# A change to a kernel

A Trainium2 kernel in raw Bass. Each change is traced through the code before it is run; then its result is given, and at the end why.

## The inputs

From the reference program:

~~~python
D_MODEL = 1024
BATCH = 1
SEQ = 256
DEPTH = 2
HEAD_DIM = 64
BRANCH_WIDTH = 256
N_HEADS_A = 4
IDX_HEADS = 4
IDX_DIM = 32
TOPK_MAX = 256
N_GROUPS_B = 4
GROUP_DIM_B = 64
CHUNK = 128
N_HEADS_C = 4
CONV_WIDTH = 3
Q_BLOCK = 128
ROPE_THETA = 10000.0
N_BRANCH = 4
N_EXPERT_GROUPS = 4
EXPERTS_PER_GROUP = 8
N_EXPERTS = N_EXPERT_GROUPS * EXPERTS_PER_GROUP
TOPK_IN_GROUP = 2
D_EXPERT = 256
MOE_BLOCK = 128
EPS = 1e-6
SPLIT_SIZES = (BRANCH_WIDTH, BRANCH_WIDTH, BRANCH_WIDTH,
               IDX_HEADS * IDX_DIM, IDX_DIM, IDX_HEADS,
               BRANCH_WIDTH, BRANCH_WIDTH,
               BRANCH_WIDTH, BRANCH_WIDTH, BRANCH_WIDTH,
               BRANCH_WIDTH, BRANCH_WIDTH, BRANCH_WIDTH,
               N_BRANCH * D_MODEL)
W_IN_COLS = sum(SPLIT_SIZES)
kernel_name = 'hybrid_gated_mixer_hmoe'
_drawn_inputs = setup_inputs
def setup_inputs(seed: int = 0) -> dict:
    key = jax.random.key(seed)
    ks = jax.random.split(key, 19)
    def nrm(k, shape, fan):
        return jax.random.normal(k, shape, jnp.float32) * fan ** -0.5
    def noise(k, shape, s):
        return jax.random.normal(k, shape, jnp.float32) * s
    return {
        'x': jax.random.normal(ks[0], (BATCH, SEQ, D_MODEL), jnp.float32),
        'positions': jnp.broadcast_to(jnp.arange(SEQ, dtype=jnp.int32), (BATCH, SEQ)),
        'norm1_g': 1.0 + noise(ks[1], (DEPTH, D_MODEL), 0.02),
        'w_in': nrm(ks[2], (DEPTH, D_MODEL, W_IN_COLS), D_MODEL),
        'sgu_ln_g': 1.0 + noise(ks[3], (DEPTH, BRANCH_WIDTH), 0.02),
        'sgu_ln_b': noise(ks[4], (DEPTH, BRANCH_WIDTH), 0.02),
        'w_spatial': nrm(ks[5], (DEPTH, N_GROUPS_B, CHUNK, CHUNK), CHUNK),
        'b_spatial': 1.0 + noise(ks[6], (DEPTH, N_GROUPS_B, CHUNK), 0.1),
        'conv_w': nrm(ks[7], (DEPTH, CONV_WIDTH, BRANCH_WIDTH), CONV_WIDTH),
        'w_branch': nrm(ks[8], (DEPTH, N_BRANCH, BRANCH_WIDTH, D_MODEL), BRANCH_WIDTH),
        'w_out': nrm(ks[9], (DEPTH, D_MODEL, D_MODEL), D_MODEL),
        'norm2_g': 1.0 + noise(ks[10], (DEPTH, D_MODEL), 0.02),
        'w_router_group': nrm(ks[11], (DEPTH, D_MODEL, N_EXPERT_GROUPS), D_MODEL),
        'b_router_group': noise(ks[12], (DEPTH, N_EXPERT_GROUPS), 0.01),
        'w_router_expert': nrm(ks[13], (DEPTH, D_MODEL, N_EXPERTS), D_MODEL),
        'b_router_expert': noise(ks[14], (DEPTH, N_EXPERTS), 0.01),
        'w_exp_gate': nrm(ks[15], (DEPTH, N_EXPERTS, D_MODEL, D_EXPERT), D_MODEL),
        'w_exp_up': nrm(ks[16], (DEPTH, N_EXPERTS, D_MODEL, D_EXPERT), D_MODEL),
        'w_exp_down': nrm(ks[17], (DEPTH, N_EXPERTS, D_EXPERT, D_MODEL), D_EXPERT),
        'norm_f_g': 1.0 + noise(ks[18], (D_MODEL,), 0.02),
    }
def setup_inputs(seed=0):
    import zlib
    import numpy as np
    out = dict(_drawn_inputs(seed))
    spreads = {}
    factors = {'sgu_ln_g': 3.628, 'sgu_ln_b': 3.573, 'b_router_group': 4.051, 'norm_f_g': 2.908}
    for name, (base, spread) in spreads.items():
        noise = np.random.default_rng([zlib.crc32(name.encode()), seed]).standard_normal(out[name].shape)
        drawn = base * np.exp(spread * noise) if base else spread * noise
        out[name] = __import__('jax').numpy.asarray(drawn.astype(out[name].dtype))
    for name, factor in factors.items():
        out[name] = (out[name] * factor).astype(out[name].dtype)
    return out
~~~

## The kernel

This version passes the check below. Parts that the changes do not touch are left out, as marked.

~~~python
import math
from contextlib import ExitStack
import numpy as np
import concourse.bass as bass
from concourse import mybir
F32 = mybir.dt.float32
F32R = mybir.dt.float32r
I32 = mybir.dt.int32
ACT = mybir.ActivationFunctionType
ALU = mybir.AluOpType
AX = mybir.AxisListType
D = 1024
T = 256
DEPTH = 2
P = 128
TT = T // P
C = D // P
BW = 256
# ... lines 19 to 22 left out
NE, NG, EG = 32, 4, 8
# ... lines 24 to 27 left out
MASKED = -1.0e30
# ... lines 29 to 37 left out
MIXER_UNITS = [("in", b[0], b[1], h)
# ... lines 39 to 47 left out
MRING = 9
UNIT = 2048
HALF = UNIT // 2
SPLITS = 4
GE = 4
GROUPS = NE // GE
# ... lines 54 to 60 stand in the diff
ACC = (7, 4, 3, 6)
# ... lines 62 to 71 stand in the diff
for _e in range(RD + 1, NE):
    if _e + 2 < NE:
        NEXT_LOADS.append(("gu", _e + 2))
    NEXT_LOADS.append(("d", _e))
def down_name(e, l):
    return DOWNS[l][(e - 1) % RD] if e else "first"
PG2, PBS, PCW, PBR = 0, C, C + 4, C + 10
NSMALL = PBR + NG + NE
PER_LAYER = dict(
# ... lines 81 to 83 left out
    conv_y=1, ln_var=1, ln_root=1, vn_dve=1, vn_done=1, sgu_mm=1, yb_done=1, yT_mm=2, yT_hi_out=4, yT_lo_out=4,
    la_mm=2, la_max=2, la_exp=2, gate_prod=8, gate_sum=6, mid_mm=2, wide_mm=4, x_mid=3,
    route_mm=2, gmax=1, gexp=1, emax=1, eexp=1, member_ok=1,
    rank_mm=1, passes_ok=1,
    pick_ok=GROUPS, wpick_ok=GROUPS, gath_mm=2 * GROUPS, gath_out=2 * GROUPS, scat_T=GROUPS, scatT_out=GROUPS,
    gu_mm=NE, silu_out=NE, hid_out=NE, hid_T=NE, hidT_out=NE, down_mm=NE, y_act=NE, y_dve=NE,
    scat_mm=4 * GROUPS - 4, x_add=4 * GROUPS, tile_mm=2)
def build(nc, x_in, positions, norm1_g, w_in, sgu_ln_g, sgu_ln_b, w_spatial, b_spatial, conv_w, w_branch,
          w_out, norm2_g, w_rg, b_rg, w_re, b_re, w_eg, w_eu, w_ed, norm_f_g, out):
    ctx = ExitStack()
    with ctx:
        def sb(name, shape, dt=F32):
            return ctx.enter_context(nc.sbuf_tensor(name, shape, dt))
        def over(name, shape, words):
            return nc.alloc_sbuf_tensor_at(name, shape, F32R, offset=arena + 4 * words)
        arena = (nc.sbuf_base + 31) // 32 * 32
        LATE = 12 * UNIT
# ... lines 101 to 107 stand in the diff
        hT_lo = over("hT_lo", [P, C, T], LATE + 5 * UNIT)
        yT_hi = over("yT_hi", [P, 2, 2, T], LATE + 6 * UNIT)
        yT_lo = over("yT_lo", [P, 2, 2, T], LATE + 6 * UNIT + HALF)
        hT = late[:, 4 * UNIT:5 * UNIT].rearrange("p (c t) -> p c t", c=C)
        x = sb("x", [P, TT, D])
        wide = sb("wide", [P, TT, D])
        qkr = sb("qkr", [P, TT, 512])
        first_down = sb("first_down", [P, UNIT])
        tmpP = first_down[:, 0:HALF].rearrange("p (t n) -> p t n", t=TT)
        idx = sb("idx", [P, TT, 256])
        br = sb("br", [P, 2, TT, 512])
# ... lines 119 to 134 stand in the diff
        slot_no = sb("slot_no", [P, SLOTS])
        slot_cur = sb("slot_cur", [P, SLOTS])
        slots_on = sb("slots_on", [P, SLOTS])
        desc = sb("desc", [P, EG])
        limits = sb("limits", [P, MAXPASS])
        eps_t = sb("eps_t", [P, 1])
        scal = sb("scal", [P, 64])
        g_rows = wide[0:2 * DEPTH * C, 1, 0:P]
        gT = sb("gT", [P, 2 * DEPTH * C])
        ir_bc = y_ab[:, 0, 0:T]
        npass = sb("npass", [1, 1], I32)
        bn = sb("bn", [P, TT, 6])
        wt = sb("wt", [P, TT, NE])
        rankm = sb("rankm", [P, TT, NE])
        def att(k):
            return ring[:, (MRING * 2 + k) * HALF:(MRING * 2 + k + 1) * HALF]
        qkT_a = att(0).rearrange("p (m t) -> p m t", m=4)
        zc = att(1).rearrange("p (h s) -> p h s", h=NH)
        sc = att(2).rearrange("p (h s) -> p h s", h=NH)
        pT = att(3).rearrange("p (b h q) -> p b h q", b=2, h=NH)
        uv = att(4).rearrange("p (t n) -> p t n", t=TT)
        vi = att(5)[:, 0:TT * 420].rearrange("p (t n) -> p t n", t=TT)
# ... lines 157 to 159 left out
        score_of = (mb[:, 0:P], mb[:, P:])
# ... lines 161 to 164 left out
        diag = mb[:, 0:T].rearrange("p (t s) -> p t s", t=TT)
        pick = idx[:, :, 0:P]
        wpick = idx[:, :, P:2 * P]
        hG = [b_.rearrange("p (c s) -> p c s", c=C) for b_ in
              (qkr[:, :, :].rearrange("p a n -> p (a n)"), yy[:, :, :, :].rearrange("p a t n -> p (a t n)"))]
        y_slots = [tmpP[:, :, :].rearrange("p a n -> p (a n)"), vl[:, :, :, :].rearrange("p a t n -> p (a t n)")]
        scat_r = qkr[:, :, :].rearrange("p a (i n) -> p (a i) n", i=2).rearrange("p i (t s) -> p i t s", t=TT)
        y_r = vl[:, :, :, :].rearrange("p a t n -> p (a t) n")
        brf = br[:, :, :, :].rearrange("p a b n -> p (a b n)")
        scatT = wr[:, :, :].rearrange("p c e -> p (c e)")[:, 0:2 * P].rearrange("p (t s) -> p t s", t=TT)
# ... lines 175 to 185 stand in the diff
            return ctx.enter_context(nc.semaphore(name))
# ... lines 187 to 193 stand in the diff
        layer_loaded, gain_loaded = sem("layer_loaded"), sem("gain_loaded")
        router_loaded, last_half = sem("router_loaded"), sem("last_half")
        out_stored, x_out = sem("out_stored"), sem("x_out")
        out_act, out_dve, gained = sem("out_act"), sem("out_dve"), sem("gained")
        tab, dve_c, pool_c = sem("tab"), sem("dve_c"), sem("pool_c")
        squares, root, inv_rms = sem("squares"), sem("root"), sem("inv_rms")
        hi_done, lo_done, half_used, xn_act = (
            sem("hi_done"), sem("lo_done"), sem("half_used"), sem("xn_act"))
        tr_out, diag_ok, ir_mm, gain_mm, gain_out = (
            sem("tr_out"), sem("diag_ok"), sem("ir_mm"), sem("gain_mm"), sem("gain_out"))
        xT_mm, xT_hi, xT_lo, ws_T = (
            sem("xT_mm"), sem("xT_hi"), sem("xT_lo"), sem("ws_T"))
        ws_ready, block_out, rot_i, rot_a, idx_T = (
            sem("ws_ready"), sem("block_out"), sem("rot_i"), sem("rot_a"), sem("idx_T"))
        idx_out, rel_mm, rel_out, qk_T, qk_out = (
            sem("idx_out"), sem("rel_mm"), sem("rel_out"), sem("qk_T"), sem("qk_out"))
        zc_mm, zc_out, zabs, zln, zarg = (
            sem("zc_mm"), sem("zc_out"), sem("zabs"), sem("zln"), sem("zarg"))
        zexp, pT_mm, pT_out, pv_mm, y_out = (
            sem("zexp"), sem("pT_mm"), sem("pT_out"), sem("pv_mm"), sem("y_out"))
        conv_y, ln_var, ln_root, vn_dve, vn_done = (
            sem("conv_y"), sem("ln_var"), sem("ln_root"), sem("vn_dve"), sem("vn_done"))
        sgu_mm, yb_done, yT_mm, yT_hi_out, yT_lo_out = (
            sem("sgu_mm"), sem("yb_done"), sem("yT_mm"), sem("yT_hi_out"), sem("yT_lo_out"))
        la_mm, la_max, la_exp, gate_prod, gate_sum = (
            sem("la_mm"), sem("la_max"), sem("la_exp"), sem("gate_prod"), sem("gate_sum"))
# ... lines 220 to 226 stand in the diff
        scat_T, scatT_out, gu_mm, silu_out = (
            sem("scat_T"), sem("scatT_out"), sem("gu_mm"), sem("silu_out"))
        hid_out, hid_T, hidT_out, down_mm = (
            sem("hid_out"), sem("hid_T"), sem("hidT_out"), sem("down_mm"))
        y_act, y_dve, scat_mm, x_add = sem("y_act"), sem("y_dve"), sem("scat_mm"), sem("x_add")
        tile_mm = [sem(f"tile_mm{q}") for q in range(4)]
        half_loaded = sem("half_loaded")
        x_slot, x_diff, x_pick, x_wpick, x_gath, x_hG = (
            sem("x_slot"), sem("x_diff"), sem("x_pick"), sem("x_wpick"), sem("x_gath"), sem("x_hG"))
        x_wT, x_scatT, x_load, x_gu, x_silu, x_hid = (
            sem("x_wT"), sem("x_scatT"), sem("x_load"), sem("x_gu"), sem("x_silu"), sem("x_hid"))
        x_end = sem("x_end")
        x_hT, x_hidT, x_dn, x_y, x_sc, x_sum = (
            sem("x_hT"), sem("x_hidT"), sem("x_dn"), sem("x_y"), sem("x_sc"), sem("x_sum"))
        def layer_count(layer):
            return lambda s_, v: (s_, PER_LAYER[s_.name] * layer + v)
        w_in_v = w_in.rearrange("l (c p) n -> l p c n", c=C)
        w_br_v = w_branch.rearrange("l b (k p) n -> l b p k n", p=P)
        w_out_v = w_out.rearrange("l (c p) n -> l p c n", p=P)
        w_eg_v = w_eg.rearrange("l e (p c) f -> (l e) p c f", c=C)
        w_eu_v = w_eu.rearrange("l e (p c) f -> (l e) p c f", c=C)
        w_ed_v = w_ed.rearrange("l e (p k) d -> (l e) p k d", k=2)
        def slot(s):
            return ring[:, s * UNIT:(s + 1) * UNIT]
# ... lines 251 to 261 left out
        def raw_half(v, l):
            s = stage(v // 2, l)
            return half_view(ring[:, s * UNIT + (v % 2) * HALF:s * UNIT + (v % 2 + 1) * HALF], v)
        def load_mixer_unit(sp, u, l):
            kind = MIXER_UNITS[u]
            s = stage(u, l)
            if kind[0] == "in":
                _, c0, n, h = kind
                dst = slot(s).rearrange("p (k n) -> p k n", k=4)[:, :, 0:n]
                src = w_in_v[l][:, 4 * h:4 * h + 4, c0:c0 + n]
            elif kind[0] == "branch":
                dst = slot(s).rearrange("p (k n) -> p k n", k=2)
                src = w_br_v[l][kind[1]]
            else:
                dst = slot(s).rearrange("p (k n) -> p k n", k=2)
                src = w_out_v[l][:, 2 * kind[1]:2 * kind[1] + 2, :]
            sp.dma_start(dst, src).then_inc(st_loaded[s], 16)
        AT = {"att": MRING * UNIT}
        AT.update({s_: s_ * UNIT for s_ in range(MRING)})
        LATE_AT = {"split": 0, "lo0": 2 * UNIT, "lo1": 3 * UNIT, "hT0": 4 * UNIT, "hT1": 5 * UNIT, "yT": 6 * UNIT}
        def pair_slot(e, l):
            name = PAIRS[l][e % RP]
            if name == "new":
                return new_pair[:]
            if name in LATE_AT:
                return late[:, LATE_AT[name]:LATE_AT[name] + 2 * UNIT]
            return ring[:, AT[name]:AT[name] + 2 * UNIT]
        def down_slot(e, l):
            name = down_name(e, l)
# ... lines 291 to 293 left out
                return brf
            if name in LATE_AT:
                return late[:, LATE_AT[name]:LATE_AT[name] + UNIT]
# ... lines 297 to 303 stand in the diff
            k = (e - 1) % RD
            return (d_loaded[k], 16 * (l * len(range(k + 1, NE, RD)) + (e - 1) // RD + 1))
        def gu_bank(e):
            return 2 if e >= NE - 2 else 2 + e % 2
# ... lines 308 to 311 left out
        def load_unit_halves(sp, u, l):
            _, c0, n, h = MIXER_UNITS[u]
            s = stage(u, l)
            for j, loaded in enumerate((half_loaded, st_loaded[s])):
# ... lines 316 to 326 stand in the diff
            for k in range(2):
                sp.dma_start(down_slot(NE - 1, l)[:, D * k:D * k + D], w_ed_v[l * NE + NE - 1][:, k, :])\
                    .then_inc(halves[k], 16)
# ... lines 330 to 332 left out
        x_pair, x_down = ring[:, MRING * UNIT:(MRING + 2) * UNIT], ring[:, (MRING + 2) * UNIT:]
        inv_freq = (ROPE_THETA ** (-np.arange(0, HD, 2) / HD)).astype(np.float32)
        SMALL_LOADS = 3 + 3 * DEPTH
# ... lines 336 to 338 left out
        xg = ring[:, UNIT:2 * UNIT].rearrange("p (t d) -> p t d", t=TT)
# ... lines 340 to 366 left out
        def g1_col(l, c):
            return gT[:, C * l + c:C * l + c + 1]
        def g2_col(l, c):
            return gT[:, C * (DEPTH + l) + c:C * (DEPTH + l) + c + 1]
# ... lines 371 to 374 left out
        xp = [x[:, t, :].rearrange("p (q c) -> p c q", c=C) for t in range(TT)]
        xnp = [wide[:, t, :].rearrange("p (c q) -> p c q", c=C) for t in range(TT)]
        def bank(b, n=1):
            return ps[:, b, :] if n == 1 else ps[:, b:b + n, :]
        with nc.Block() as whole:
            @whole.tensor
            def _(pe):
                pe.wait_ge(pool_c, 2)
# ... lines 383 to 387 left out
                for l in range(DEPTH):
# ... lines 389 to 408 left out
                    def in_half(v, use, layout="natural", between=None):
# ... lines 410 to 414 left out
                        begin, end = chunks[0][0] == 0, chunks[-1][0] == C - 1
# ... lines 416 to 422 left out
                        elif layout == "transposed":
# ... lines 424 to 659 left out
                    def router_logits(t, q):
                        pe.wait_ge(*(L(xT_lo, 10), L(xT_lo, 11), L(xT_lo, 12), L(xT_lo, 13))[2 * t + q])
                        for c in range(4 * q, 4 * q + 4):
                            ins = mm(ps[:, t, 0:NG + NE], hT[:, c, P * t:P * t + P], wr[:, c, :],
                                     start=(c == 0), stop=(c == C - 1), skip_group_check=True)
# ... lines 665 to 690 left out
                    m0, m1 = member[:, 0:1, :], member[:, 1:2, :]
                    mm(ps[:, 2, 0:64], incl_T[:], member[:], start=True, stop=False, skip_group_check=True)
# ... lines 693 to 697 left out
                    def gather(g, dst_done):
                        for b in range(2):
# ... lines 700 to 702 left out
                                    ins = mm(ps[:, b, P * c:P * c + P], wide[:, t, P * cc:P * cc + P],
                                             pick[:, t, :], start=(t == 0), stop=(t == TT - 1),
                                             skip_group_check=True)
# ... lines 706 to 712 stand in the diff
                            for j in range(4):
                                ins = mm(ps[32 * j:32 * j + 32, b, 0:P], hg[:, c, SLOTS * i:SLOTS * i + SLOTS],
                                         w[:, :, c, 64 * j:64 * j + 64], start=(c == 0), stop=(c == C - 1))
                        ins.then_inc(done, 1)
# ... lines 717 to 741 left out
                    def gate_up_expert(e):
                        pe.wait_ge(*gu_loads(e, l))
                        if e % GE == 0:
                            pe.wait_ge(*L(gath_out, 2 * (e // GE) + 1))
                        if e == NE - 2:
# ... lines 747 to 753 stand in the diff
                            pe.wait_ge(last_half, 16 * (l + 1))
                        else:
                            pe.wait_ge(*d_loads(e, l))
# ... lines 757 to 763 left out
                    def wpick_by_tiles():
                        pe.wait_ge(*L(wpick_ok, GROUPS))
                        pe.wait_ge(*L(hid_out, LASTG + 1))
                        for i in range(GE):
# ... lines 768 to 774 left out
                    def scatter_expert(e):
# ... lines 776 to 781 left out
                        for t in range(TT):
                            for q in range(4):
                                ins = mm(ps[:, ACC[q], 256 * t:256 * t + 256], scat_r[32 * q:32 * q + 32, i, t, :],
                                         y_r[32 * q:32 * q + 32, i, :], start=(i == 0 and t == 0), stop=(i == GE - 1),
                                         skip_group_check=True)
                                if i == GE - 1:
                                    ins.then_inc(tile_mm[q], 1)
                    def scatter_group(g, banks):
                        pe.wait_ge(*L(scatT_out, g + 1))
                        pe.wait_ge(*L(y_act, GE * g + GE))
                        pe.wait_ge(*L(y_dve, GE * g + GE))
# ... lines 793 to 811 left out
                    for e in range(NE):
                        g, i = e // GE, e % GE
# ... lines 814 to 831 left out
                        if e == NE // 2:
                            pe.wait_ge(*L(passes_ok, 1))
# ... lines 834 to 841 left out
                def extra_pass():
                    n = pe.snap(extra)
                    pe.wait_ge(x_pick, n + 1)
                    gather(0, x_gath)
                    pe.wait_ge(x_wpick, n + 1)
                    wpick_transposes(x_wT)
# ... lines 848 to 854 stand in the diff
                                     ident[0:SLOTS, 0:SLOTS], start=True, stop=True)
                        ins.then_inc(x_hT, 1)
# ... lines 857 to 868 left out
                for l in range(DEPTH):
# ... lines 870 to 879 left out
            def _(sp):
# ... lines 881 to 887 left out
                for l in range(DEPTH):
                    L = layer_count(l)
                    for u in range(MRING, NU):
# ... lines 891 to 897 stand in the diff
                            sp.wait_ge(*L(pv_mm, 2))
                            sp.wait_ge(*L(vn_done, 1))
                        elif name == "br":
# ... lines 901 to 906 stand in the diff
                            sp.wait_ge(*L(half_used, 2 * NU - 4))
                        elif name == "lo0" or (name == "split" and kind == "g"):
                            sp.wait_ge(*L(half_used, 2 * NU - 2))
                        elif name in ("split", "lo1"):
                            sp.wait_ge(*L(half_used, 2 * NU))
                        elif name == "hT0":
                            sp.wait_ge(*L(route_mm, TT))
                        else:
                            sp.wait_ge(*L(lo_done, 2 * last_unit(name + (kind == "u"), l) + 2))
                        if kind == "d":
                            load_down(sp, e, l)
                        else:
                            load_gate_or_up(sp, "gu".index(kind), e, l)
                    for kind, e in NEXT_LOADS:
                        if kind == "gu":
                            sp.wait_ge(*L(gu_mm, e - RP + 1))
# ... lines 923 to 929 left out
                    if l + 1 < DEPTH:
                        for u in range(MRING):
                            s_ = stage(u, l + 1)
                            if s_ in DOWNS[l]:
                                last = max(e for e in range(NE) if down_name(e, l) == s_)
                                sp.wait_ge(*L(down_mm, last + 1))
                            else:
                                last = max(e for e in range(NE) if PAIRS[l][e % RP] == s_ - s_ % 2)
                                sp.wait_ge(*L(gu_mm, last + 1))
                            (load_unit_halves if u < 1 else load_mixer_unit)(sp, u, l + 1)
                    sp.wait_ge(*L(passes_ok, 1))
                    most = sp.value_load(npass[0:1, 0:1], min_val=1, max_val=MAXPASS)
                    def extra_pass(g):
                        n = sp.snap(extra)
                        for i in range(GE):
                            sp.wait_ge(x_dn, 4 * n + i + 1)
                            for part, src in enumerate((w_eg_v, w_eu_v)):
                                sp.dma_start(x_pair[:, part * UNIT:(part + 1) * UNIT]
                                             .rearrange("p (c f) -> p c f", c=C),
                                             src[l * NE + g * GE + i]).then_inc(x_load, 16)
                            sp.dma_start(x_down.rearrange("p (k d) -> p k d", k=2), w_ed_v[l * NE + g * GE + i])\
                                .then_inc(x_load, 16)
                        sp.reg_add(extra, extra, 1)
                    with sp.If(most > 1):
                        sp.wait_ge(*L(gu_mm, NE))
# ... lines 955 to 958 left out
                sp.wait_ge(*L(gu_mm, max(e for e in range(NE) if PAIRS[DEPTH - 1][e % RP] == 0) + 1))
# ... lines 960 to 969 left out
            def _(act):
                act.dma_start(pos_i[:], positions[0].rearrange("(t p) -> p t", p=P),
                              allow_slow_non_contiguous=True).then_inc(pos_loaded, 16)
                for k, src in enumerate((norm1_g, norm2_g)):
                    act.dma_start(g_rows[DEPTH * C * k:DEPTH * C * (k + 1), :],
# ... lines 975 to 977 left out
                act.wait_ge(pool_c, 1)
                preload_sqrt()
                act.wait_ge(gain_mm, 1)
                nc.scalar.activation(gT[:], ps[:, 1, 0:2 * DEPTH * C], ACT.Copy).then_inc(gain_out, 1)
                for l in range(DEPTH):
# ... lines 983 to 1182 left out
                    A(rt[:, 0:8], rt[:, 8:16], ACT.Exp).then_inc(gexp, 1)
                    act.wait_ge(*L(emax, 1))
                    A(rt[:, 16:32], rt[:, 64:80], ACT.Exp).then_inc(eexp, 1)
                    def silu_of(e):
                        act.wait_ge(*L(gu_mm, e + 1))
                        A(silu[:, e % 2, :], ps[:, gu_bank(e), 0:64], ACT.Silu).then_inc(silu_out, 1)
# ... lines 1189 to 1194 left out
                    for e in range(NE):
                        g, i = e // GE, e % GE
# ... lines 1197 to 1215 left out
                        if e == NE // 2:
                            act.wait_ge(*L(passes_ok, 1))
                            most = act.value_load(npass[0:1, 0:1], min_val=1, max_val=MAXPASS)
                    def extra_pass():
# ... lines 1220 to 1222 left out
                        for i in range(GE):
                            act.wait_ge(x_gu, 4 * n + i + 1)
# ... lines 1225 to 1228 left out
                    if l + 1 < DEPTH:
                        act.wait_ge(*L(gu_mm, NE))
# ... lines 1231 to 1239 left out
                for t in range(TT):
                    act.wait_ge(*layer_count(DEPTH - 1)(x_add, 4 * (GROUPS - 1) + 2 * t + 2))
                    square_of_x(t)
                root_of_mean(act, 2 * DEPTH)
                act.wait_ge(gained, 1)
                act.wait_ge(inv_rms, 2 * DEPTH + 1)
# ... lines 1246 to 1252 left out
            def _(pool):
                for i in range(HD // 2):
                    nc.gpsimd.memset(freq[:, i:i + 1], float(inv_freq[i]))
                for i in range(EG):
                    nc.gpsimd.memset(desc[:, i:i + 1], float(EG - i))
                nc.gpsimd.memset(eps_t[:], EPS)
# ... lines 1259 to 1266 stand in the diff
                               allow_small_or_imprecise_dtypes=True)
                nc.gpsimd.affine_select(out=ident[:], in_=ones[:], compare_op=ALU.is_equal, fill=0.0, base=0,
# ... lines 1269 to 1278 stand in the diff
                    ins.then_inc(pool_c, 1)
                    return n[0]
                def small_load(at, src, layers=slice(0, DEPTH)):
# ... lines 1282 to 1284 left out
                def layer_load(layer):
                    for k, src in enumerate((sgu_ln_g, sgu_ln_b)):
                        pool.dma_start(lnp[:, k, :], src[layer].rearrange("(o n) -> o n", o=1)
                                       .broadcast_to([P, BW])).then_inc(layer_loaded, 16)
                    pool.dma_start(ws, w_spatial[layer].rearrange("g t s -> t g s")).then_inc(layer_loaded, 16)
                def router_load(layer):
                    pool.dma_start(wr[:, :, 0:NG], w_rg[layer].rearrange("(c p) e -> p c e", c=C))\
                        .then_inc(router_loaded, 16)
                    pool.dma_start(wr[:, :, NG:], w_re[layer].rearrange("(c p) e -> p c e", c=C))\
# ... lines 1294 to 1300 left out
                for l in range(DEPTH):
                    L = layer_count(l)
                    if l > 0:
                        last = layer_count(l - 1)
                        pool.wait_ge(*last(down_mm, max(e for e in range(NE) if down_name(e, l - 1) == "lo0") + 1))
# ... lines 1306 to 1315 left out
                    for t in range(TT):
# ... lines 1317 to 1327 left out
                        pool.wait_ge(pool_c, k)
# ... lines 1329 to 1337 left out
                    for t in range(TT):
# ... lines 1339 to 1348 left out
                        pool.wait_ge(pool_c, k)
# ... lines 1350 to 1352 left out
                    if l == 0:
                        for layer_no in range(DEPTH):
# ... lines 1355 to 1358 left out
                        small_load(PG2, norm2_g.rearrange("l (p c) -> p l c", c=C))
                        small_load(PBR, b_rg.rearrange("(o l) e -> o l e", o=1).broadcast_to([P, DEPTH, NG]))
                        small_load(PBR + NG, b_re.rearrange("(o l) e -> o l e", o=1).broadcast_to([P, DEPTH, NE]))
                    pool.wait_ge(layer_loaded, 16 * 3 * (l + 1))
                    pool.wait_ge(*L(vn_dve, 1))
                    k = link(nc.gpsimd.tensor_tensor(vn[:], vn[:], lnp[:, 0:1, :].broadcast_to([P, TT, BW]),
                                                     ALU.mult))
                    pool.wait_ge(pool_c, k)
                    nc.gpsimd.tensor_tensor(vn[:], vn[:], lnp[:, 1:2, :].broadcast_to([P, TT, BW]), ALU.add)\
# ... lines 1368 to 1375 left out
                    def by_slot(ap):
                        return ap.rearrange("p (i s) -> p i s", i=GE)
                    def by_expert(ap):
                        return ap.rearrange("p (i o) -> p i o", o=1).broadcast_to([P, GE, SLOTS])
                    pool.wait_ge(*L(passes_ok, 1))
                    for g in range(GROUPS):
                        pool.wait_ge(*L(pick_ok, g + 1))
                        if g >= 1:
                            pool.wait_ge(*L(scat_T, g))
                        for t in range(TT):
# ... lines 1386 to 1391 stand in the diff
                        pool.wait_ge(x_slot, pool.snap(writes))
                        for t in range(TT):
                            ins = nc.gpsimd.tensor_tensor(by_slot(pick[:, t, :]),
                                                          by_expert(rankm[:, t, bass.ds(g * GE, GE)]),
                                                          slot_cur[:].rearrange("p (o s) -> p o s", o=1)
                                                          .broadcast_to([P, GE, SLOTS]), ALU.subtract)
                        ins.then_inc(x_diff, 1)
                        pool.wait_ge(x_pick, n + 1)
                        for t in range(TT):
                            ins = nc.gpsimd.tensor_tensor(by_slot(wpick[:, t, :]), by_slot(pick[:, t, :]),
                                                          by_expert(wt[:, t, bass.ds(g * GE, GE)]), ALU.mult)
# ... lines 1403 to 1415 left out
            def _(dve):
                V = nc.vector
                n = [0]
                def link(ins):
                    n[0] += 1
                    ins.then_inc(dve_c, 1)
                    dve.wait_ge(dve_c, n[0])
# ... lines 1423 to 1425 left out
                dve.wait_ge(pool_c, 1)
# ... lines 1427 to 1439 left out
                link(nc.vector.tensor_scalar(turn, red, math.pi, 2 * math.pi, ALU.is_gt, ALU.mult))
# ... lines 1441 to 1458 left out
                for l in range(DEPTH):
# ... lines 1460 to 1556 left out
                    def ln_stats():
                        dve.wait_ge(*L(block_out, 6))
                        for t in range(TT):
                            link(V.bn_stats(bn[:, t, :], uv[:, t, BW:]))
# ... lines 1561 to 1563 left out
                    def ln_apply():
# ... lines 1565 to 1567 left out
                        for t in range(TT):
                            ins = V.tensor_scalar(vn[:, t, :], uv[:, t, BW:], lmv[:, t, 0:1], lsd[:, t:t + 1],
                                                  ALU.subtract, ALU.mult)
                        ins.then_inc(vn_dve, 1)
                    def sgu_gate():
                        dve.wait_ge(*L(sgu_mm, 1))
                        for g in range(NG):
# ... lines 1575 to 1580 left out
                    def sparse_logits(t, banks, buf):
                        w = P * (t + 1)
                        m = mb[:, 0:P] if t == 0 else mb[:, P:]
# ... lines 1584 to 1595 left out
                    def y_evac_a(t):
# ... lines 1597 to 1601 left out
                        for r in range(2):
                            ins = V.tensor_tensor(
                                y_ab[:, t, :].rearrange("p (m r f) -> p r m f", m=2, r=2)[:, r],
                                ps[:, 7, 0:BW].rearrange("p (m r f) -> p r m f", m=2, r=2)[:, r],
# ... lines 1606 to 1648 left out
                    dve.wait_ge(*L(ws_T, 1))
                    V.tensor_tensor(wsT[:], bank(4).rearrange("p (g t) -> p g t", g=NG),
                                    incl_T[:].rearrange("p (o t) -> p o t", o=1).broadcast_to([P, NG, P]),
# ... lines 1652 to 1657 stand in the diff
                    lo(8)
                    scaled_evac(3, bdT, bank(3))
                    index_score(1)
# ... lines 1661 to 1730 left out
                    V.memset(rt[:, 96:112], -TAKEN)
# ... lines 1732 to 1734 left out
                    def mid_scaled(k):
                        t, c0 = k // 2, 4 * (k % 2)
                        g2_part = gT[:, C * (DEPTH + l) + c0:C * (DEPTH + l) + c0 + 4]\
# ... lines 1738 to 1770 left out
                    V.tensor_tensor(r3(8, NG), g_logit, bc(top_g, NG), ALU.subtract).then_inc(gmax, 1)
# ... lines 1772 to 1795 left out
                    def pick_group(g):
# ... lines 1797 to 1799 left out
                        V.tensor_tensor(pick.rearrange("p t (i s) -> p t i s", i=GE),
# ... lines 1801 to 1803 left out
                                        .broadcast_to([P, TT, GE, SLOTS]), ALU.is_equal).then_inc(pick_ok, 1)
# ... lines 1805 to 1808 left out
                    part, sum_g, sum_e = r3(144, EG), r2(164), r2(166)
# ... lines 1810 to 1824 left out
                    V.tensor_copy(npass[:], cnts[0:1, :]).then_inc(passes_ok, 1)
# ... lines 1826 to 1829 left out
                    def gather_out(g):
                        for b in range(2):
                            dve.wait_ge(*L(gath_mm, 2 * g + b + 1))
                            gather_evac(hG[g % 2], b).then_inc(gath_out, 1)
# ... lines 1834 to 1838 left out
                    def hidden_expert(e):
                        dve.wait_ge(*L(silu_out, e + 1))
                        hidden(e % 2, gu_bank(e)).then_inc(hid_out, 1)
# ... lines 1842 to 1851 left out
                    for e in range(NE):
# ... lines 1853 to 1869 left out
                        if e == NE // 2:
                            dve.wait_ge(*L(passes_ok, 1))
# ... lines 1872 to 1916 left out
                dve.wait_ge(*layer_count(DEPTH - 1)(x_add, 4 * GROUPS))
                V.tensor_tensor(xg[:, 0, :], x[:, 0, :], gain, ALU.mult).then_inc(gained, 1)
                inverse_rms(dve, link, 2 * DEPTH)
                dve.wait_ge(inv_rms, 2 * DEPTH + 1)
# ... lines 1921 to 1942 left out
~~~

## The check

Each version is built for the chip and then run in the instruction-level simulator with its race detector on. The run must end, and the outputs must be finite and agree with the reference within bounds. A version can fail by a data race, a semaphore race, a deadlock, NaN or inf, wrong values, a read of memory that it has not written, or a refusal by the build. The simulator fills memory that was never written with NaN and refuses most reads of bytes that still belong to an earlier tile. The race detector takes semaphore waits and drains, with what follows from them, as order. Queue order serves between TensorE's matmuls and transposes, except in the row-tile case below; on another engine it does not order a compute instruction's write after an earlier compute instruction's read, whatever the distance. It also counts as data races, when nothing orders them, two engines on one PSUM bank and 32-partition quadrant, reads included; two matmuls from different row tiles of one tiling mode into one bank and quadrant; and two Pool instructions in which different Q7 cores both read or both write the same 16 partitions, the cores being counted from each operand's start partition. A wait on an engine's compute instruction covers its earlier compute instructions. Most reads of SBUF or PSUM bytes last written under another tensor's name are refused, padding included.

## Change 1, to the kernel above

~~~diff
--- before.py
+++ after.py
@@ -54,7 +54,7 @@
 SLOTS = 32
 MAXPASS = T // SLOTS
 OFFSET = (0, 2)
-PAIRS = ((0, "new", "att", "split", 2, 4, 6), ("new", "att", 2, 4, 6, 0, "split"))
+PAIRS = (("new", 0, "att", "split", 2, 4, 6), ("new", "att", 2, 4, 6, 0, "split"))
 DOWNS = (("hT1", "hT0", "lo0", "lo1", 8, "yT", "att", "br"), ("att", 8, "br", "yT", "lo0", "lo1", "hT1", "hT0"))
 RP, RD = 7, 8
 LASTG = NE - GE
@@ -62,10 +62,10 @@
 XT_BANK = (2, 5, 7, 4, 3)
 XT_GROUPS = ((0,), (1, 2), (3, 4), (5, 6), (7,))
 XT_GROUP_OF = (0, 1, 1, 2, 2, 3, 3, 4)
-FIRST_LOADS = ((("g", 1), ("u", 1), ("d", 0), ("g", 2), ("u", 2), ("d", 7), ("g", 0), ("u", 0), ("g", 4), ("u", 4), ("g", 5),
+FIRST_LOADS = ((("g", 0), ("u", RP), ("d", 0), ("g", 2), ("u", 2), ("d", 7), ("g", 1), ("u", 1), ("u", 0), ("g", 4), ("u", 4), ("g", 5),
                 ("u", 5), ("d", 1), ("d", 8), ("g", 6), ("u", 6), ("d", 6), ("d", 5), ("d", 3), ("g", 3), ("u", 3),
                 ("d", 4), ("d", 2)),
-               (("g", 0), ("u", 0), ("d", 0), ("g", 1), ("u", 1), ("d", 1), ("g", 2), ("u", 2), ("g", 3), ("u", 3), ("g", 4),
+               (("g", 0), ("u", RP), ("d", 0), ("g", 1), ("u", 1), ("d", 1), ("u", 0), ("g", 2), ("u", 2), ("g", 3), ("u", 3), ("g", 4),
                 ("u", 4), ("d", 7), ("d", 3), ("d", 2), ("g", 5), ("d", 4), ("u", 5), ("d", 5), ("g", 6), ("u", 6),
                 ("d", 6), ("d", 8)))
 NEXT_LOADS = [("gu", _e) for _e in range(RP, RD + 3)]
@@ -101,7 +101,13 @@
         ring = sb("ring", [P, LATE])
         late = sb("late", [P, 7 * UNIT])
         new_pair = sb("new_pair", [P, 2 * UNIT])
+        masks = sb("masks", [P, 2, 2 * P])
         yy = sb("yy", [P, 2, TT, BW])
+        mb = sb("mb", [P, 384])
+        wsT = sb("wsT", [P, NG, P])
+        CORNER = LATE + 9 * UNIT
+        corner = nc.alloc_sbuf_tensor_at("corner", [P, UNIT], F32, offset=arena + 4 * CORNER)
+        first_pair = nc.alloc_sbuf_tensor_at("first_pair", [P, 2, 2 * UNIT], F32, offset=arena + 4 * (LATE + 7 * UNIT))
         split_hi = over("split_hi", [P, SPLITS, HALF], LATE)
         split_lo = over("split_lo", [P, SPLITS, HALF], LATE + 2 * UNIT)
         hT_hi = over("hT_hi", [P, C, T], LATE + 4 * UNIT)
@@ -119,16 +125,13 @@
         y_ab, y_c = yy[:, 0], yy[:, 1]
         vl = first_down[:, HALF:].rearrange("p (k t n) -> p k t n", k=2, t=TT)
         vc, lnp = vl[:, 0], vl[:, 1]
-        mb = sb("mb", [P, 384])
         small_all = sb("small_all", [P, DEPTH, NSMALL])
         ws = y_c.rearrange("p t n -> p (t n)").rearrange("p (g s) -> p g s", g=NG)
-        wsT = sb("wsT", [P, NG, P])
         wr = sb("wr", [P, C, NG + NE])
         ident = sb("ident", [P, P])
         ones = sb("ones", [P, P])
         incl_T = sb("incl_T", [P, P])
-        mask_a = sb("mask_a", [P, 2 * P])
-        mask_c = sb("mask_c", [P, 2 * P])
+        mask_a, mask_c = masks[:, 0], masks[:, 1]
         cos_a, sin_a = sb("cos_a", [P, TT, HD]), sb("sin_a", [P, TT, HD])
         cos_i, sin_i = sb("cos_i", [P, TT, ID]), sb("sin_i", [P, TT, ID])
         pos_i = sb("pos_i", [P, TT], I32)
@@ -175,11 +178,11 @@
         hid = wsT[:, :, :].rearrange("p g s -> p (g s)")[0:SLOTS, :].rearrange("p (a f) -> p a f", a=2)
         silu = mb[:, 0:128].rearrange("p (a f) -> p a f", a=2)
         hidT = mb[:, 128:256].rearrange("p (a k s) -> p a k s", a=2, k=2)
-        yyf = yy[:, :, :, :].rearrange("p a t n -> p (a t n)")
-        rl = yyf[:, 512:512 + TT * 36].rearrange("p (t e) -> p t e", t=TT)
-        member = yyf[:, 640:704].rearrange("p (t e) -> p t e", t=TT)
-        prod32 = yyf[:, 704:768].rearrange("p (t g e) -> p t g e", t=TT, g=NG)
-        rt = yyf[:, 768:1024]
+        routing = wsT[:, :, :].rearrange("p g s -> p (g s)")
+        rl = routing[:, 128:128 + TT * 36].rearrange("p (t e) -> p t e", t=TT)
+        member = routing[:, 200:264].rearrange("p (t e) -> p t e", t=TT)
+        prod32 = routing[:, 264:328].rearrange("p (t g e) -> p t g e", t=TT, g=NG)
+        rt = routing[:, 328:512]
         cnts = scal[:, 56:57]
         ps = ctx.enter_context(nc.psum_tensor("ps", [P, 8, 512], F32))
         def sem(name):
@@ -187,7 +190,7 @@
         st_loaded = [sem(f"st_loaded{i}") for i in range(MRING)]
         gu_loaded = [sem(f"gu_loaded{i}") for i in range(RP)]
         d_loaded = [sem(f"d_loaded{i}") for i in range(RD)]
-        first_loaded = sem("first_loaded")
+        first_loaded, corner_loaded = sem("first_loaded"), sem("corner_loaded")
         x_loaded1 = sem("x_loaded1")
         x_loaded, pos_loaded, g1_loaded, once_loaded = (sem("x_loaded"), sem("pos_loaded"), sem("g1_loaded"),
                                                         sem("once_loaded"))
@@ -220,7 +223,7 @@
         mid_mm, x_mid, route_mm, gmax = sem("mid_mm"), sem("x_mid"), sem("route_mm"), sem("gmax")
         gexp, emax, eexp, member_ok, rank_mm = (
             sem("gexp"), sem("emax"), sem("eexp"), sem("member_ok"), sem("rank_mm"))
-        passes_ok = sem("passes_ok")
+        passes_ok, masks_ok = sem("passes_ok"), sem("masks_ok")
         wide_mm = sem("wide_mm")
         pick_ok, wpick_ok, gath_mm, gath_out = (
             sem("pick_ok"), sem("wpick_ok"), sem("gath_mm"), sem("gath_out"))
@@ -297,7 +300,10 @@
             at = (MRING + 2) * UNIT if name == "att" else AT[name]
             return ring[:, at:at + UNIT]
         def gu_loads(e, l):
-            return (gu_loaded[e % RP], 32 * (l * len(range(e % RP, NE, RP)) + e // RP + 1))
+            loads = 32 * (l * len(range(e % RP, NE, RP)) + e // RP + 1)
+            if e % RP == 0:
+                loads -= 32 * l + (32 if e else 16)
+            return (gu_loaded[e % RP], loads)
         def d_loads(e, l):
             if e == 0:
                 return (first_loaded, 16 * (l + 1))
@@ -316,11 +322,13 @@
                 sp.dma_start(slot(s).rearrange("p (k n) -> p k n", k=4)[:, 2 * j:2 * j + 2, 0:n],
                              w_in_v[l][:, 4 * h + 2 * j:4 * h + 2 * j + 2, c0:c0 + n]).then_inc(loaded, 16)
         def load_gate_or_up(sp, part, e, l):
-            w = pair_slot(e, l)[:, part * UNIT:(part + 1) * UNIT]
+            in_corner = (part, e) == (1, 0)
+            w = corner[:] if in_corner else pair_slot(e, l)[:, part * UNIT:(part + 1) * UNIT]
+            early = part == 1 and e in (0, RP)
             sp.dma_start(w.rearrange("p (c f) -> p c f", c=C), (w_eg_v, w_eu_v)[part][l * NE + e])\
-                .then_inc(gu_loaded[e % RP], 16)
+                .then_inc(corner_loaded if early else gu_loaded[e % RP], 16)
         def load_gate_up(sp, e, l):
-            for part in range(2):
+            for part in range(1 if e == RP else 2):
                 load_gate_or_up(sp, part, e, l)
         def load_last_down(sp, l):
             halves = (last_half, d_loads(NE - 1, l)[0])
@@ -706,7 +714,7 @@
                             if dst_done is gath_mm or b == 1:
                                 ins.then_inc(dst_done, 1)
                     def gate_up(w, hg, i, b, done, second_half=None):
-                        w = w.rearrange("p (s c f) -> p s c f", s=2, c=C)
+                        w = w.rearrange("p s (c f) -> p s c f", c=C)
                         for c in range(C):
                             if c == C // 2 and second_half is not None:
                                 pe.wait_ge(*second_half)
@@ -747,7 +755,10 @@
                             pe.wait_ge(*L(scatT_out, GROUPS))
                         if e == NE - 1:
                             pe.wait_ge(*L(hid_out, e))
-                        gate_up(pair_slot(e, l), hG[e // GE % 2], e % GE, gu_bank(e), gu_mm,
+                        if e in (0, RP):
+                            pe.wait_ge(corner_loaded, 32 * (l + 1))
+                        pair = pair_slot(e, l).rearrange("p (s n) -> p s n", s=2) if e else first_pair[:, :, 0:UNIT]
+                        gate_up(pair, hG[e // GE % 2], e % GE, gu_bank(e), gu_mm,
                                 L(gath_out, 2 * (e // GE) + 2) if e % GE == 0 else None)
                     def down_expert(e):
                         if e == NE - 1:
@@ -848,7 +859,7 @@
                     pe.wait_ge(x_hG, n + 1)
                     for i in range(GE):
                         pe.wait_ge(x_load, 192 * n + 48 * (i + 1))
-                        gate_up(x_pair, hG[0], i, 2, x_gu)
+                        gate_up(x_pair.rearrange("p (s n) -> p s n", s=2), hG[0], i, 2, x_gu)
                         pe.wait_ge(x_hid, 4 * n + i + 1)
                         for k in range(2):
                             ins = mm(ps[:, 4, SLOTS * k:SLOTS * k + SLOTS], hid[:, 0, k::2],
@@ -891,7 +902,7 @@
                         sp.wait_ge(*L(lo_done, 2 * (u - MRING + 1)))
                         load_mixer_unit(sp, u, l)
                     for kind, e in FIRST_LOADS[l]:
-                        name = down_name(e, l) if kind == "d" else PAIRS[l][e]
+                        name = down_name(e, l) if kind == "d" else "yy" if (kind, e) == ("u", 0) else PAIRS[l][e % RP]
                         if name == "new":
                             pass
                         elif name == "first":
@@ -901,6 +912,8 @@
                             sp.wait_ge(*L(gate_prod, 8))
                         elif name == "att":
                             sp.wait_ge(*L(pv_mm, 4))
+                        elif name == "yy":
+                            sp.wait_ge(*L(yT_mm, 2))
                         elif name == "hT1":
                             sp.wait_ge(*L(half_used, 2 * NU - 8))
                         elif name == "yT":
@@ -1259,8 +1272,7 @@
                 nc.gpsimd.memset(slots_on[:], float(SLOTS))
                 for i in range(MAXPASS):
                     nc.gpsimd.memset(limits[:, i:i + 1], float(SLOTS * i) if i else -1.0)
-                nc.gpsimd.memset(mask_a[:], 0.0)
-                nc.gpsimd.memset(mask_c[:], 0.0)
+                nc.gpsimd.memset(masks[:], 0.0)
                 nc.gpsimd.memset(ones[:], 1.0).then_inc(pool_c, 1)
                 pool.wait_ge(pool_c, 1)
                 nc.gpsimd.iota(slot_no[:], pattern=[[1, SLOTS]], base=1, channel_multiplier=0,
@@ -1269,10 +1281,12 @@
                                         pattern=[[-1, P]], channel_multiplier=1)
                 nc.gpsimd.affine_select(out=incl_T[:], in_=ones[:], compare_op=ALU.is_ge, fill=0.0, base=0,
                                         pattern=[[1, P]], channel_multiplier=-1)
-                nc.gpsimd.affine_select(out=mask_a[:, P:], in_=mask_a[:, P:], compare_op=ALU.is_ge, fill=MASKED,
-                                        base=0, pattern=[[-1, P]], channel_multiplier=1)
-                nc.gpsimd.affine_select(out=mask_c[:, P:], in_=mask_c[:, P:], compare_op=ALU.is_gt, fill=MASKED,
-                                        base=0, pattern=[[-1, P]], channel_multiplier=1).then_inc(pool_c, 1)
+                def mask_columns():
+                    nc.gpsimd.affine_select(out=mask_a[:, P:], in_=mask_a[:, P:], compare_op=ALU.is_ge, fill=MASKED,
+                                            base=0, pattern=[[-1, P]], channel_multiplier=1)
+                    return nc.gpsimd.affine_select(out=mask_c[:, P:], in_=mask_c[:, P:], compare_op=ALU.is_gt,
+                                                   fill=MASKED, base=0, pattern=[[-1, P]], channel_multiplier=1)
+                mask_columns().then_inc(pool_c, 1)
                 n = [2]
                 def link(ins):
                     n[0] += 1
@@ -1386,6 +1400,11 @@
                             ins = nc.gpsimd.tensor_tensor(by_slot(wpick[:, t, :]), by_slot(pick[:, t, :]),
                                                           by_expert(wt[:, t, GE * g:GE * g + GE]), ALU.mult)
                         ins.then_inc(wpick_ok, 1)
+                        if g == 0 and l + 1 < DEPTH:
+                            pool.wait_ge(*L(gu_mm, 1))
+                            k = link(nc.gpsimd.memset(masks[:], 0.0))
+                            pool.wait_ge(pool_c, k)
+                            mask_columns().then_inc(masks_ok, 1)
                     most = pool.value_load(npass[0:1, 0:1], min_val=1, max_val=MAXPASS)
                     def extra_pass(g):
                         n = pool.snap(extra)
@@ -1652,6 +1671,8 @@
                                     ALU.mult).then_inc(ws_ready, 1)
                     lo(6)
                     scaled_evac(2, qkT_c[:, 2:4, :], bank(1))
+                    if l:
+                        dve.wait_ge(masks_ok, l)
                     index_score(0)
                     lo(7)
                     top_rounds(0, 4)
~~~

### Trace

1. The diff, hunk by hunk.
- `PAIRS[0]`: expert 0 moves to "new", expert 1 to ring slot 0.
- `FIRST_LOADS`: adds `("u", RP)` early and moves `("u", 0)` later in both layers.
- Allocation: `masks`, `yy`, `mb`, `wsT` follow `new_pair`; new aliases `corner` and `first_pair`.
- `mb`, `wsT` leave their old place; `mask_a`, `mask_c` become views of `masks`.
- `rl`, `member`, `prod32`, `rt` move from `yy` into `wsT`.
- New semaphores `corner_loaded`, `masks_ok`.
- `gu_loads`: new count for `e % RP == 0`.
- `load_gate_or_up`, `load_gate_up`: up of expert 0 goes to `corner`; ups of 0 and 7 count on `corner_loaded`.
- `gate_up` and its callers: `w` arrives as `p s n`; expert 0 reads `first_pair[:, :, 0:UNIT]`.
- SP: name "yy" waits on `yT_mm`.
- Pool: one `masks` memset, `mask_columns`, rebuild at `g == 0`.
- DVE: waits `masks_ok` in layer 1.

2. Addresses in words from `arena`. `ring` is 0..LATE, `late` ends at LATE+7·UNIT, `new_pair` covers LATE+7·UNIT..LATE+9·UNIT. `CORNER = LATE + 9 * UNIT` is the first word after it, provided the `sb` allocations are contiguous as the existing `over` calls assume. From there: `masks` 0..512, `yy` 512..1536, `mb` 1536..1920, `wsT` 1920..2432. `corner` has 2048 words, so it covers `masks`, `yy`, `mb` and `wsT` words 0..127. `masks` equals the two old masks in size and the aliases take no room, so the total is unchanged.

3. What does expert 0 read? `first_pair` is `[P, 2, 2*UNIT]` at LATE+7·UNIT. Row s=0, columns 0:2048, is `new_pair[:, 0:UNIT]`, where `("g", 0)` lands. Row s=1 starts 4096 words on, at LATE+9·UNIT, which is `corner`. The step of 4096 elements lies inside one partition row of `first_pair` (8192 words) and is below the 16-bit limit of 32768 that the Trainium skill page "SBUF — State Buffer" gives. Addresses and shapes agree with the reference data.

4. Semaphore counts on `gu_loaded[0]`. Experts 0, 7, 14, 21, 28 use it. Per layer: gate 0 gives 16, gate 7 gives 16 (`range(1 if e == RP else 2)`), the other three give 32 each, total 128. Formula, l=0: e=0 gives 32−16=16; e=7 gives 64−32=32; e=14 gives 96−32=64; e=28 gives 160−32=128. For l=1: e=0 gives 32·6−32−16=144=128+16; e=7 gives 224−64=160. Gate 7 is issued after `sp.wait_ge(*L(gu_mm, e - RP + 1))`, i.e. `gu_mm` 1, so it cannot fill the count for e=0. Each target matches the increments.

5. `corner_loaded`. Two DMAs per layer, 32 in all, and PE waits for `32 * (l + 1)`, the full sum, so no partial count of either DMA satisfies it. Layer 1's pair is issued after SP's waits on `gu_mm` of layer 0 in `NEXT_LOADS`, which lie beyond expert 7's wait. `("u", 7)` resolves to `PAIRS[l][0]`, "new", no wait, and writes `new_pair[:, UNIT:]`, which expert 0 no longer reads. Its earlier reader in layer 0 is expert 28, whose `gu_mm` SP has to cover.

6. Does the `corner` DMA overwrite bytes still in use? It waits `L(yT_mm, 2)`, and SP has by then waited `pv_mm` 4 ("att", for `("g", 2)` or `("g", 1)`) and `gate_prod` 8 ("br") in layer 0. `yT_mm` follows the transposes of `y_ab`, which follow attention (`masks`, `mb`) and the SGU (`wsT` read by `sgu_mm`). The readers themselves are in lines left out. The printed order gives no conflict.

7. Routing views. `rl` 128..200, `member` 200..264, `prod32` 264..328, `rt` 328..512: all above word 127, clear of `corner`. `rt` shrinks from 256 to 184 columns; the highest printed uses are `r3(144, EG)`, `r2(164)`, `r2(166)`, ending at 168. Other uses are left out. `hid` is `wsT[0:32]` over all 512 words and now overlaps the routing views; `hid` is first written after `hid_T`-side work of expert 0, after `passes_ok` and `pick_ok`, and picks use `rankm` and `wt`, separate tensors. No printed routing read comes later.

8. Writers into the `corner` range during the experts. `silu = mb[:, 0:128]` is written after `act.wait_ge(*L(gu_mm, e + 1))`, so after expert 0's reads. `hG[1]` is `yy`, written by `gather_evac` for g=1 after `gath_mm` 3; gather(1) needs `pick_ok` 2, which follows group 0's use of `pick`; its place in PE order is left out. Pool's `masks` memset waits `L(gu_mm, 1)`. Expert 0 needs `gath_out`, `gu_loaded[0]` and `corner_loaded`, not Pool's group 1, so that wait forms no cycle. `link` plus `pool.wait_ge(pool_c, k)` orders the memset before `mask_columns`, and `masks_ok` reaches 1 once, for `dve.wait_ge(masks_ok, l)` at l=1.

9. Under which name were expert 0's bytes last written? The gate DMA writes `pair_slot(0, l)`, which returns `new_pair[:]`. The up DMA writes `w = corner[:]`. The read is `first_pair[:, :, 0:UNIT]` in `mm(..., w[:, :, c, 64 * j:64 * j + 64], ...)`. `first_pair` occurs twice in the diff: its allocation and this read. No instruction writes through it. The first matmul, l=0, e=0, c=0, j=0, reads words 0..63 of s=0, last written as `new_pair`, and words 0..63 of s=1, last written as `corner` over bytes earlier written as `masks`. The check refuses most reads of bytes last written under another tensor's name. Is this closed by the existing aliases? `split_hi`, `hT_hi` and the other `over` tensors are F32R tensors placed with `alloc_sbuf_tensor_at` on the bytes of `late`; `hT` is read through `late` by `router_logits`, and the writer of those words is left out, so it cannot be told whether that read crosses names. On the printed lines nothing writes as `first_pair`, and the read meets bytes owned by `new_pair` and `corner`.

10. Reads after the experts. `masks` is rewritten whole by the memset, `yy` and `mb` are written under their own names before reuse as `hG[1]`, `silu` and `hidT`; `wsT` is rewritten whole in layer 1. These come after step 9's point in any case.

11. Weighing. Counts, addresses and waits hold in steps 2 to 8, with possible races only in lines left out (step 6 and the `hG[1]` order in step 8). Step 9's read happens on every schedule, at the first gate-up matmul of layer 0, with the right values at the right addresses but under a name that never wrote them. The forecast is a refused read of bytes that belong to another tensor; a pass would need the simulator to accept the `alloc_sbuf_tensor_at` alias as sharing ownership with `new_pair` and `corner`.

Verdict before the run: it reads memory that it has not written, or goes out of bounds (chance of passing: 36 in 100).

### Result

The version read memory that it had not written, or went out of bounds.

~~~text
RuntimeError: Attempt to read data for sbuf tensor first_pair_50 (id: 14) accessed memory that's potentially conflicting with
  - new_pair (line 96, 
~~~

## Trying a fix

Step 9 found it: `first_pair_50 (id: 14)` is expert 0's read, and the message, cut after `new_pair (line 96, `, names the gate's writer; line 96 is the `return` in `sb`. All "new" traffic needs one name, which also covers up 7 between the two rows.

~~~diff
--- before.py
+++ after.py
@@ -107,6 +107,6 @@
         wsT = sb("wsT", [P, NG, P])
         CORNER = LATE + 9 * UNIT
-        corner = nc.alloc_sbuf_tensor_at("corner", [P, UNIT], F32, offset=arena + 4 * CORNER)
-        first_pair = nc.alloc_sbuf_tensor_at("first_pair", [P, 2, 2 * UNIT], F32, offset=arena + 4 * (LATE + 7 * UNIT))
+        first_pair = nc.alloc_sbuf_tensor_at("first_pair", [P, 2, 2 * UNIT], F32, offset=arena + 4 * (CORNER - 2 * UNIT))
+        corner = first_pair[:, 1, 0:UNIT]
         split_hi = over("split_hi", [P, SPLITS, HALF], LATE)
         split_lo = over("split_lo", [P, SPLITS, HALF], LATE + 2 * UNIT)
@@ -286,5 +286,5 @@
             name = PAIRS[l][e % RP]
             if name == "new":
-                return new_pair[:]
+                return first_pair[:, 0, :]
             if name in LATE_AT:
                 return late[:, LATE_AT[name]:LATE_AT[name] + 2 * UNIT]
@@ -324,5 +324,5 @@
         def load_gate_or_up(sp, part, e, l):
             in_corner = (part, e) == (1, 0)
-            w = corner[:] if in_corner else pair_slot(e, l)[:, part * UNIT:(part + 1) * UNIT]
+            w = corner if in_corner else pair_slot(e, l)[:, part * UNIT:(part + 1) * UNIT]
             early = part == 1 and e in (0, RP)
             sp.dma_start(w.rearrange("p (c f) -> p c f", c=C), (w_eg_v, w_eu_v)[part][l * NE + e])\
~~~

Gate 0, up 0 and every later load of the "new" slot are now written as `first_pair`, and experts 0, 7, 14, 21 and 28 read that name. Addresses, counts and room stay; `new_pair` only reserves its bytes. The main risk is hidden behind the first fault: a left-out line may still use `mb`, `yy` or `wsT` after `yT_mm` 2, or address `rt` past column 184. That keeps the odds moderate. Chance of passing: 66 in 100.

The patched version passed the check.

The run confirms that one name lifts the refusal. The three hunks were tested only together and only in the simulator, not on a chip, so "All "new" traffic needs one name" is unproven: naming only expert 0's two loads `first_pair` was not tried. The patch only quiets the check: addresses, transfers and waits are unchanged. It gives up no overlap. The forecast's doubts about left-out lines were guesses.

## Why change 1 failed

The rule that decides the case comes from the check's description: most reads of bytes last written under another tensor's name are refused, and this matmul's read is one of them. Before the change no alias stood between the loads and the matmuls of expert 0; `pair_slot` gave both the same tensor. Only the checker objects here: the bytes are the right ones, and the read follows the waits on `gu_loaded[0]` and `corner_loaded`.

The trace in hindsight. Step 9 decided it, and the run settles its doubt about aliases: sharing an address does not share ownership.

Step 8 says "`pick_ok` 2, which follows group 0's use of `pick`" as fact; those waits in `pick_group` are left out. Steps 2, 5, 6, 7 and 8 also rested partly on left-out lines or assumed contiguity. Step 6 is false where it says SP has waited `gate_prod` 8 ("br") before the `corner` DMA in layer 0: `("d", 7)` resolves to `DOWNS[0][6]`, "att", and "br" belongs to `("d", 8)`, which comes after `("u", 0)`. Step 7 has the order of `hid` reversed: the transposes read `hid` after it is written, as the wait on `x_hid` in `extra_pass` shows. The counts of step 4 recompute: 16, 32, 64, 128, 144, 160. The patched version keeps the same overlay, `yT_mm` wait and mask rebuild and passes, so the races doubted in steps 6 and 8 did not show in the check.

To carry over. When a change reads bytes through an `alloc_sbuf_tensor_at` alias, check for each read that the last write of those bytes went through the same tensor's name; views of one tensor keep a single name.
